# A change to a kernel

A Trainium2 kernel in raw Bass. Each change is traced through the code before it is run; then its result is given, and at the end why.

## The inputs

From the reference program:

~~~python
D_MODEL = 1024
BATCH = 1
SEQ = 512
DEPTH = 1
GRID_W = 64
CTX_LEN = 256
HEAD_DIM = 64
BRANCH_W = 256
N_BRANCH = 4
A_HQ = 4
A_HKV = 2
C_HQ = 4
C_HKV = 2
WINDOW = 128
Q_BLOCK = 128
F_GROUPS = 4
F_GROUP_W = 64
G_HEADS = 4
G_DK = 64
G_DV = 64
G_CHUNK = 32
N_EXPERTS = 16
N_GROUPS = 4
EXPERTS_PER_GROUP = N_EXPERTS // N_GROUPS
TOP_K = 2
D_EXPERT = 256
ROPE_THETA = 10000.0
EPS = 1e-6
MOD_CHUNKS = 6
IN_WIDTHS = (
    A_HQ * HEAD_DIM, A_HKV * HEAD_DIM, A_HKV * HEAD_DIM,
    F_GROUPS * F_GROUP_W,
    C_HQ * HEAD_DIM, C_HKV * HEAD_DIM, C_HKV * HEAD_DIM,
    G_HEADS * G_DK, G_HEADS * G_DK, G_HEADS * G_DK,
    G_HEADS * G_DV, G_HEADS * G_DV,
    N_BRANCH * D_MODEL,
)
IN_SPLITS = tuple(int(v) for v in np.cumsum(IN_WIDTHS)[:-1])
IN_COLS = int(sum(IN_WIDTHS))
kernel_name = 'hybrid_gated_branch_dit_trunk'
_drawn_inputs = setup_inputs
def setup_inputs(seed: int = 0) -> dict:
    key = jax.random.key(seed)
    ks = jax.random.split(key, 24)
    f32 = jnp.float32
    def nrm(k, shape, fan_in, gain=1.0):
        return jax.random.normal(k, shape, f32) * (gain * fan_in ** -0.5)
    def gain_vec(k, shape):
        return 1.0 + 0.05 * jax.random.normal(k, shape, f32)
    return {
        'x': jax.random.normal(ks[0], (BATCH, SEQ, D_MODEL), f32),
        'c': jax.random.normal(ks[1], (BATCH, D_MODEL), f32),
        'ctx': jax.random.normal(ks[2], (BATCH, CTX_LEN, D_MODEL), f32),
        'c_ctx': jax.random.normal(ks[3], (D_MODEL,), f32),
        'mod_w': nrm(ks[4], (DEPTH, D_MODEL, MOD_CHUNKS * D_MODEL), D_MODEL, 0.5),
        'mod_b': 0.01 * jax.random.normal(ks[5], (DEPTH, MOD_CHUNKS * D_MODEL), f32),
        'norm1_g': gain_vec(ks[6], (DEPTH, D_MODEL)),
        'norm2_g': gain_vec(ks[7], (DEPTH, D_MODEL)),
        'w_in': nrm(ks[8], (DEPTH, D_MODEL, IN_COLS), D_MODEL),
        'qnorm_a': gain_vec(ks[9], (DEPTH, HEAD_DIM)),
        'knorm_a': gain_vec(ks[10], (DEPTH, HEAD_DIM)),
        'qnorm_c': gain_vec(ks[11], (DEPTH, HEAD_DIM)),
        'knorm_c': gain_vec(ks[12], (DEPTH, HEAD_DIM)),
        'sink_c': 0.5 * jax.random.normal(ks[13], (DEPTH, C_HQ), f32),
        'hgrn_lb_logits': 0.5 * jax.random.normal(ks[14], (2, DEPTH, G_HEADS * G_DK), f32),
        'hgrn_onorm_g': gain_vec(ks[15], (DEPTH, G_DV)),
        'w_branch': nrm(ks[16], (DEPTH, N_BRANCH, BRANCH_W, D_MODEL), BRANCH_W),
        'w_out': nrm(ks[17], (DEPTH, D_MODEL, D_MODEL), D_MODEL),
        'router_w': nrm(ks[18], (D_MODEL, N_EXPERTS), D_MODEL),
        'router_b': 0.01 * jax.random.normal(ks[19], (N_EXPERTS,), f32),
        'moe_w1': nrm(ks[20], (DEPTH, N_EXPERTS, D_MODEL, D_EXPERT), D_MODEL),
        'moe_w3': nrm(ks[21], (DEPTH, N_EXPERTS, D_MODEL, D_EXPERT), D_MODEL),
        'moe_w2': nrm(ks[22], (DEPTH, N_EXPERTS, D_EXPERT, D_MODEL), D_EXPERT),
    }
def setup_inputs(seed=0):
    import zlib
    import numpy as np
    out = dict(_drawn_inputs(seed))
    spreads = {}
    factors = {'ctx': 3.568,
     'qnorm_a': 7.944,
     'knorm_a': 8.0,
     'qnorm_c': 7.936,
     'knorm_c': 7.038,
     'sink_c': 8.0,
     'hgrn_onorm_g': 4.815}
    for name, (base, spread) in spreads.items():
        noise = np.random.default_rng([zlib.crc32(name.encode()), seed]).standard_normal(out[name].shape)
        drawn = base * np.exp(spread * noise) if base else spread * noise
        out[name] = jnp.asarray(drawn.astype(out[name].dtype))
    for name, factor in factors.items():
        out[name] = (out[name] * factor).astype(out[name].dtype)
    return out
~~~

## The kernel

This version passes the check below. Parts that the changes do not touch are left out, as marked.

~~~python
from contextlib import ExitStack
import numpy as np
import concourse.bass as bass
from concourse import mybir
ALU = mybir.AluOpType
ACT = mybir.ActivationFunctionType
AX = mybir.AxisListType
F32 = mybir.dt.float32
P = 128
D = 1024
KD = D // P
SEQ, CTX = 512, 256
XT, CT = SEQ // P, CTX // P
# ... lines 14 to 19 left out
NE, NG = 16, 4
FE = 256
# ... lines 22 to 26 left out
RING = 3
# ... lines 28 to 33 left out
EOFF = TOK + 2 * XT
TABW = EOFF + NE
# ... lines 36 to 45 stand in the diff
         + [("gate", 3, 0), ("gate", 3, 1), ("gate", 1, 0), ("gate", 1, 1)]
         + [("gate", 0, 0), ("gate", 0, 1), ("gate", 2, 0), ("gate", 2, 1), ("out", 0), ("out", 1)])
N_LOADS = len(LOADS)
GATE_ORDER = [3, 1, 0, 2]
def proj_groups():
    out = []
    for n, load in enumerate(LOADS):
        if load[0] != "in":
            continue
# ... lines 55 to 60 left out
def gate_steps():
    return [(b, half, j, LOADS.index(("gate", b, half))) for b in GATE_ORDER for half in range(2) for j in range(4)]
def gate_bank(g):
    if 7 <= g <= 24:
        return 6, 1
    return (0 if g % 2 else 6), 2
# ... lines 67 to 78 stand in the diff
    if br == 0:
        return list(range(NT)), 0
    return [4, 5] + list(range(max(0, t - 1), min(XT - 1, t + 1) + 1)), 256
def build(nc, A, out):
    ctx = ExitStack()
    with ctx:
        def sb(name, shape):
            return ctx.enter_context(nc.sbuf_tensor(name, shape, F32))
        def sem(name):
            return ctx.enter_context(nc.semaphore(name))
# ... lines 89 to 91 left out
        cols = sb("cols", [P, 80])
# ... lines 93 to 95 left out
        modc = sb("modc", [P, 48, 2])
        A1 = sb("A1", [P, KD, 2])
        A2 = sb("A2", [P, KD])
# ... lines 99 to 103 left out
        rw = sb("rw", [P, KD, NE])
        stat = sb("stat", [P, 64])
        mhalf = sb("mhalf", [P, 12])
        edec = sb("edec", [P, NT, 4, NCH])
        gate = sb("gate", [P, XT, NE])
        gate_of = sb("gate_of", [P, NE])
# ... lines 110 to 115 stand in the diff
            n = int(np.prod(shape))
            v = arena[:, at:at + n]
# ... lines 118 to 123 left out
        R_YT, R_QK, R_V, R_G = 27648, 31744, 36352, 37888
        ring = region(R_RING, RING, KD + 2, CW)
        hT = region(R_HT, KD, SEQ)
        hcT = region(R_HC, KD, CTX)
        xin = region(R1, NT, D)
# ... lines 129 to 169 left out
        m2bc = region(R1, D)
        mcast = region(R1 + 1024, KD, P)
        junk = region(R1 + 4096, D)
        m5bc = region(R1 + 5120, D)
        xr = region(R_QK, XT, D)
        xn2 = region(R_YT, XT, D)
        h2T = hT
        hg = region(R_HT, 2, D)
        hgT = region(R_HT + 2048, KD, P)
        PICKS = 4
        pick = region(R_HT + 3072, PICKS * XT * P // 2).bitcast(mybir.dt.bfloat16).rearrange("p (a t n) -> p a t n", a=PICKS, t=XT)
        ys = region(R_YT, 2, D)
# ... lines 182 to 185 left out
        N_OUT = LOADS.index(("out", 0))
        at1 = [R_G] + [SLOT * ((N_OUT - 1 + i) % RING) for i in range(3)] + [R_G + 3 * WE, R_QK]
        w13 = [region(a, 2, KD, FE) for a in at1]
        w2 = [[region(a, D), region(b, D)] for a, b in
              ((R_G + 2 * WE, R_G + 2 * WE + D), (R1 + 2048, R1 + 3072), (2 * WE, SLOT + 2 * WE), (2 * SLOT + 2 * WE, R_V),
# ... lines 191 to 197 stand in the diff
        def const(name):
            i = TABLE.index(name) * P
            return tab[:, i:i + P]
        ident = const("ident")
        rows_in, table_in, small_in = sem("rows_in"), sem("table_in"), sem("small_in")
        x_in = [sem(f"x_in{t}") for t in range(NT)]
        ring_in = [sem(f"ring_in{i}") for i in range(RING)]
        ring_used = [sem(f"ring_used{i}") for i in range(RING)]
        mrow_mm, mrow_ready, mrowT = sem("mrow_mm"), sem("mrow_ready"), sem("mrowT")
# ... lines 207 to 214 stand in the diff
        xT_done, raw_act, raw_dve, hT_x, hT_c, modc_step = sem("xT_done"), sem("raw_act"), sem("raw_dve"), sem("hT_x"), sem("hT_c"), sem("modc_step")
        pj_mm, pj_done, qk_zero = sem("pj_mm"), sem("pj_done"), sem("qk_zero")
# ... lines 217 to 231 left out
        mod_ready, mcast_ready, mbc_mm, mbc_ready = sem("mod_ready"), sem("mcast_ready"), sem("mbc_mm"), sem("mbc_ready")
        wo_mm, wo_add, ssq2, xn2_done, x2T_mm, h2T_act, h2T_dve, masks_ready = (
            sem("wo_mm"), sem("wo_add"), sem("ssq2"), sem("xn2_done"), sem("x2T_mm"), sem("h2T_act"), sem("h2T_dve"), sem("masks_ready"))
# ... lines 235 to 241 left out
        h_mm, silu_ready, a_done, y_mm, ys_done = sem("h_mm"), sem("silu_ready"), sem("a_done"), sem("y_mm"), sem("ys_done")
# ... lines 243 to 254 left out
        def used_value(n):
            return n // RING + 1
# ... lines 257 to 278 left out
        def done(r):
            return NE * r + (STEPS - NE)
        def done_of_two(r):
            return (NE // 2) * r + (STEPS - NE) // 2
        def nth(r, i, o):
# ... lines 284 to 291 stand in the diff
        @block.sync
        def _(sp):
            mw = A["mod_w"][0].rearrange("(k p) c -> p k c", p=P)
            wi = A["w_in"][0].rearrange("(k p) c -> p k c", p=P)
            wo = A["w_out"][0].rearrange("(k p) c -> p k c", p=P)
            def load(n):
                if n >= RING:
                    sp.wait_ge(ring_used[n % RING], used_value(n - RING))
                what, c = LOADS[n][0], LOADS[n][1]
                dst, ready = ring[:, n % RING, 0:KD, :], ring_in[n % RING]
                if what == "gate":
                    half = LOADS[n][2]
                    at = GATE0 + c * D + half * CW
                    sp.dma_start(dst, wi[:, :, at:at + CW]).then_inc(ready, 16)
                    wbr = A["w_branch"][0, c][:, half * CW:(half + 1) * CW]
                    if c in (0, 2):
                        for a in range(2):
                            sp.dma_start(ring[a * HD:(a + 1) * HD, n % RING, KD:KD + 2, :],
                                         wbr[a * 2 * HD:(a + 1) * 2 * HD, :].rearrange("(j p) n -> p j n", j=2)).then_inc(ready, 16)
                    else:
                        sp.dma_start(ring[:, n % RING, KD:KD + 2, :], wbr.rearrange("(k p) n -> p k n", p=P)).then_inc(ready, 16)
# ... lines 313 to 317 left out
            sp.dma_start(rows[0:8, :], rowview(A["c"][0])).then_inc(rows_in, 16)
            sp.dma_start(rows[8:16, :], rowview(A["c_ctx"])).then_inc(rows_in, 16)
            sp.dma_start(rows[16:64, :], rowview(A["mod_b"][0])).then_inc(rows_in, 16)
            sp.dma_start(rows[64:72, :], rowview(A["norm1_g"][0])).then_inc(rows_in, 16)
            sp.dma_start(rows[72:80, :], rowview(A["norm2_g"][0])).then_inc(rows_in, 16)
            sp.dma_start(tab[:, 0:P], A["table"][:, 0:P]).then_inc(rows_in, 16)
            xs = A["x"][0].rearrange("(t p) d -> t p d", p=P)
            cs = A["ctx"][0].rearrange("(t p) d -> t p d", p=P)
# ... lines 326 to 335 left out
            sp.dma_start(tab[:, P:], A["table"][:, P:]).then_inc(table_in, 16)
            sp.dma_start(rope[:, :, :, :], A["rope"].rearrange("(t p) f -> p t f", p=P)
                         .rearrange("p t (a f) -> p t a f", a=2)).then_inc(small_in, 16)
            for i, name in enumerate(["qnorm_a", "knorm_a", "qnorm_c", "knorm_c"]):
                sp.dma_start(gain4[:, i], A[name].partition_broadcast(P).rearrange("q a d -> q (a d)")).then_inc(small_in, 16)
# ... lines 341 to 347 stand in the diff
            sp.dma_start(lb, A["hgrn_lb_logits"].partition_broadcast(P).rearrange("q a b d -> q (a b d)")).then_inc(small_in, 16)
            second_gate = LOADS.index(("gate", 3, 1))
# ... lines 350 to 352 left out
            for c in range(2):
                sp.dma_start(dftL[:, c], A["dft_long"][c, 0:HALF, 0:HALF + 1].rearrange("(s p) t -> p s t", p=P)).then_inc(dft_in, 16)
            sp.dma_start(dftM[0:1, :], A["dft_long"][0, HALF:HALF + 1, 0:HALF + 1]).then_inc(dft_in, 16)
# ... lines 356 to 359 left out
            def load_mod(m, half):
                if m:
                    sp.wait_ge(mod_used, 2 * (m - 1) + half + 1)
                k = slice(4 * half, 4 * half + 4)
# ... lines 364 to 369 left out
            sp.wait_ge(mod_used, 2 * MODS)
# ... lines 371 to 383 stand in the diff
            xds = xd.rearrange("(t p) d -> t p d", p=P)
            os = out[0].rearrange("(t p) d -> t p d", p=P)
            for t in range(XT):
# ... lines 387 to 405 stand in the diff
                    sp.wait_ge(y_mm, done(r) + max(c - 3, 0))
                    load_expert(c % 4, e)
            extra_rounds(sp, weights)
        @block.tensor
        def _(pe):
            def mm(o, l, r, start, stop):
                return nc.tensor.matmul(o, l, r, start=start, stop=stop, skip_group_check=True)
            def turn(o, i, n=P):
                return nc.tensor.transpose(o, i, ident[0:n, 0:n])
            pe.wait_ge(rows_in, 96)
            turn(ps[:, 0, 0:80], rows[0:80, :], 80).then_inc(rowsT, 1)
            def turn_x(t):
# ... lines 418 to 422 left out
                for k in range(KD):
                    last = turn(ps[:, first + k // 4, (k % 4) * P:(k % 4 + 1) * P], xin[:, t, k * P:(k + 1) * P])
                last.then_inc(xT_done, 1)
            def first_mod(i):
# ... lines 427 to 438 left out
                if i >= 2:
                    pe.wait_ge(mrow_mm, i + 1)
                    nc.tensor.sem_inc(ring_used[i - 2], 1)
# ... lines 442 to 461 left out
            def proj_first(g):
                n, c, kind, t = groups[g]
# ... lines 464 to 475 left out
            def proj(g):
                n, c, kind, t = groups[g]
# ... lines 478 to 484 left out
                lo, hi = {0: (256, 512), 2: (0, 256), 4: (0, 256)}.get(c, (0, 512)) if t >= XT else {1: (256, 512)}.get(c, (0, 512))
# ... lines 486 to 498 left out
                if g + 1 == len(groups) or groups[g + 1][0] != n:
                    pe.wait_ge(pj_mm, g + 1)
                    nc.tensor.sem_inc(ring_used[slot], 1)
# ... lines 502 to 576 left out
            def gate_rows(g, first, end):
# ... lines 578 to 580 left out
                if first == 0:
                    pe.wait_ge(ring_in[n % RING], ring_value(n))
# ... lines 583 to 593 left out
                if j == 3:
                    pe.wait_ge(gate_mm, g + 1)
                    nc.tensor.sem_inc(ring_used[n % RING], 1)
# ... lines 597 to 675 left out
            def scores(u):
                br, j, t = units[u]
                tiles, _ = unit_keys(br, t)
# ... lines 679 to 697 left out
            def turn_probs(u):
                br, j, t = units[u]
                tiles, _ = unit_keys(br, t)
# ... lines 701 to 705 left out
            def probs_v(u):
                br, j, t = units[u]
                tiles, _ = unit_keys(br, t)
# ... lines 709 to 743 left out
            def w_out(t):
                for half in range(2):
                    n, m = N_OUT + half, 2 * t + half
                    pe.wait_ge(ring_in[n % RING], ring_value(n))
# ... lines 748 to 754 left out
            def turn_x2(t):
                pe.wait_ge(xn2_done, t + 1)
# ... lines 757 to 776 left out
            for n in range(N_OUT, N_LOADS):
                nc.tensor.sem_inc(ring_used[n % RING], 1)
# ... lines 779 to 797 left out
            def turn_tokens(par):
                for k in range(KD):
                    last = turn(ps[:, k // 4, (k % 4) * P:(k % 4 + 1) * P], hg[:, par, k * P:(k + 1) * P])
                last.then_inc(hg_mm, 1)
            def hidden(parts, slots):
                for k in range(KD):
                    for (rows_of, c), q in zip(parts, slots):
                        last = mm(ps[rows_of, 2, :].rearrange("p (w f) -> p w f", w=2), hgT[:, k, rows_of], w13[q][:, :, k, :],
                                  k == 0, k == KD - 1)
                last.then_inc(h_mm, 1)
            def outputs(par, parts, slots):
                for half in range(2):
                    for f in range(2):
                        for (rows_of, c), q in zip(parts, slots):
                            last = mm(ps[rows_of, 4 + 2 * par + half, :], aT[:, f, rows_of], w2[q][f][:, half * 512:(half + 1) * 512],
                                      f == 0, f == 1)
                last.then_inc(y_mm, 1)
            def turn_hidden():
                for f in range(2):
                    last = turn(ps[:, 3, f * P:(f + 1) * P], a_tok[:, f * P:(f + 1) * P])
# ... lines 818 to 824 stand in the diff
                        pe.wait_ge(tokb_ready, f + 1)
                    else:
                        pe.wait_ge(tok_ready, f)
                    for s in range(first, first + count):
                        pe.wait_ge(pick_ready, s + 1)
                        picks(f, s, step_parts(s))
# ... lines 831 to 833 left out
                def outputs_step(s):
                    pe.wait_ge(aT_ready, s + 1)
# ... lines 836 to 848 stand in the diff
                    if s + 1 < len(TOKEN_GROUPS):
                        pick_group(s + 1)
                    if s + 1 < STEPS:
# ... lines 852 to 856 left out
                outputs_step(STEPS - 1)
            def experts(r):
                whole = [(slice(0, P), None)]
                pe.wait_ge(aT_ready, done(r))
                def pick_columns(first, count):
                    for c in range(first, first + count):
# ... lines 863 to 866 left out
                        picks(f, c, [(slice(0, P), c)])
                def turn_expert(i, o):
                    pe.wait_ge(hg_in[o % 2], 16 * nth_of_two(r, i, o))
                    turn_tokens(o % 2)
# ... lines 871 to 879 stand in the diff
                    if not is_last(i, o):
                        turn_expert(i, o + 1)
# ... lines 882 to 893 left out
        def _(act):
            A_ = nc.scalar.activation
            act.wait_ge(cols_ready, 1)
            A_(econd[:, :], cols[:, 0:16], ACT.Exp, scale=-1.0).then_inc(econd_ready, 1)
# ... lines 898 to 901 left out
            def sum_squares(t):
# ... lines 903 to 905 left out
                A_(gf[:, 0:2, :].rearrange("p a b -> p (a b)"), xin[:, t], ACT.Square,
                   accum_out=stat[:, t:t + 1]).then_inc(ssq_done, 1)
# ... lines 908 to 910 left out
            def modulate_ctx(k):
                A_(hcT[:, k, :], hcT[:, k, :], ACT.Identity, bias=modc[:, k, 1:2], scale=A1[:, k, 1:2]).then_inc(hT_c, 1)
# ... lines 913 to 938 left out
            def take(g):
                n, c, kind, t = groups[g]
                act.wait_ge(pj_mm, g + 1)
                B = ps[:, proj_bank(g), :]
                heads = lambda a, b: B[:, a:b].rearrange("p (h e) -> p h e", e=HD)
                def queries(first):
                    return copy(qk[:, t, first:first + 4, :].rearrange("p (a b) e -> p b a e", a=2),
                                B[:, 0:256].rearrange("p (b a e) -> p b a e", b=2, a=2))
                if c == 3:
                    last = A_(gf[:, t, :], B, ACT.Exp, scale=-1.0)
                elif c == 2:
                    if t < XT:
                        copy(gq[:, t], B[:, 256:512])
                        A_(egate[:, t], B[:, 256:512], ACT.Exp, scale=-1.0)
                    copy(qk[:, t, 10:12, :], heads(0, 128))
                    last = copy(v[:, t, 128:256], B[:, 128:256])
                elif c == 4:
                    if t < XT:
                        copy(gg[:, t], B[:, 256:512])
                        act.wait_ge(silu_q, 1)
                        A_(egate[:, t], B[:, 256:512], ACT.Exp, scale=-1.0)
                    last = copy(gv[:, t], B[:, 0:256])
                elif c == 0:
                    if t < XT:
                        queries(0)
                        copy(qk[:, t, 4:6, :], heads(256, 384))
                        last = copy(v[:, t, 0:128], B[:, 384:512])
                    else:
                        copy(qk[:, t, 4:6, :], heads(0, 128))
                        last = copy(v[:, t, 0:128], B[:, 128:256])
                elif kind == "feat":
                    last = copy(fuT[:, t, :], B)
                else:
                    last = queries(6)
                last.then_inc(pj_done, 1)
# ... lines 974 to 1010 left out
            def tanh(g):
# ... lines 1012 to 1014 left out
                A_(th[:, g % 2, :], ps[:, gate_bank(g)[0], :], ACT.Tanh, scale=0.5).then_inc(th_ready, 1)
# ... lines 1016 to 1045 left out
            def exp_scores(u):
                br, j, t = units[u]
                tiles, lo = unit_keys(br, t)
                w = len(tiles) * P
                for a in range(2):
# ... lines 1051 to 1056 left out
                    if br:
                        A_(stat[:, b3 + 2:b3 + 3], sink[:, h:h + 1], ACT.Exp, bias=stat[:, b3:b3 + 1])
                    A_(Pr[:, a, 0:w], S[:, lo:lo + w], ACT.Exp, bias=stat[:, b3:b3 + 1], scale=SCALE,
                       accum_out=stat[:, b3 + 1:b3 + 2]).then_inc(p_ready, 1)
            exp_scores(0)
            tanh(7)
            for u, (br, j, t) in enumerate(units):
# ... lines 1064 to 1074 left out
                    copy((m2bc, m5bc)[i], ps[:, 4:6, :].rearrange("p a b -> p (a b)")).then_inc(mbc_ready, 1)
            def modulate_x2(t):
# ... lines 1077 to 1084 stand in the diff
                    act.wait_ge(ssq2, t)
                A_(junk, xr[:, t], ACT.Square, accum_out=stat[:, 32 + t:33 + t]).then_inc(ssq2, 1)
# ... lines 1087 to 1089 left out
            act.wait_ge(rt_mm, XT)
            A_(rt[:, 0:64], ps[:, 4, 0:64], ACT.Exp, scale=-1.0).then_inc(rt_exp, 1)
# ... lines 1092 to 1098 stand in the diff
                modulate()
                for s in range(STEPS):
                    act.wait_ge(h_mm, s + 1)
                    A_(sl, ps[:, 2, 0:256], ACT.Silu).then_inc(silu_ready, 1)
                    if s + 1 < STEPS:
# ... lines 1104 to 1122 left out
        def _(dve):
            V = nc.vector
            steps = [0]
            def link(ins):
                steps[0] += 1
                ins.then_inc(dve_step, 1)
                dve.wait_ge(dve_step, steps[0])
# ... lines 1130 to 1135 left out
            V.tensor_copy(cols[:, :], ps[:, 0, 0:80]).then_inc(cols_ready, 1)
# ... lines 1137 to 1149 left out
            def normalise_x(t):
                dve.wait_ge(ssq_done, t + 1)
                rsqrt(stat[:, t:t + 1], stat[:, t:t + 1], 1.0 / D)
                V.tensor_scalar(xin[:, t], xin[:, t], stat[:, t:t + 1], None, ALU.mult).then_inc(xn_done, 1)
# ... lines 1154 to 1165 left out
            def modulate_x(k):
                V.tensor_scalar(hT[:, k, :], hT[:, k, :], A1[:, k, 0:1], modc[:, k, 0:1], ALU.mult, ALU.add).then_inc(hT_x, 1)
# ... lines 1168 to 1184 left out
            dve.wait_ge(small_in, 160)
# ... lines 1186 to 1339 left out
            def softmax(u):
                br, j, t = units[u]
                tiles, lo = unit_keys(br, t)
                w = len(tiles) * P
                dve.wait_ge(sc_done, u + 1)
                for a in range(2):
# ... lines 1346 to 1352 left out
                    link(V.tensor_reduce(stat[:, b3:b3 + 1], S[:, lo:lo + w], AX.X, ALU.max))
                    if br:
                        link(V.tensor_scalar(stat[:, b3:b3 + 1], stat[:, b3:b3 + 1], SCALE, sink[:, h:h + 1], ALU.mult, ALU.max))
                        V.tensor_scalar(stat[:, b3:b3 + 1], stat[:, b3:b3 + 1], -1.0, None, ALU.mult).then_inc(neg_ready, 1)
                    else:
                        V.tensor_scalar(stat[:, b3:b3 + 1], stat[:, b3:b3 + 1], -SCALE, None, ALU.mult).then_inc(neg_ready, 1)
                for a in range(2):
                    b3 = 8 + 4 * ((2 * u + a) % 4)
                    dve.wait_ge(p_ready, 2 * u + a + 1)
                    if br:
                        link(V.tensor_tensor(stat[:, b3 + 1:b3 + 2], stat[:, b3 + 1:b3 + 2], stat[:, b3 + 2:b3 + 3], ALU.add))
                    link(V.reciprocal(stat[:, b3 + 3:b3 + 4], stat[:, b3 + 1:b3 + 2]))
                    V.tensor_scalar(Pr[:, a, 0:w], Pr[:, a, 0:w], stat[:, b3 + 3:b3 + 4], None, ALU.mult).then_inc(ps_ready, 1)
            softmax(0)
            gated(7)
            for u in range(NU):
                pt_copy(u)
                if u + 1 < NU:
                    softmax(u + 1)
                mod_partial(u // 2, u % 2)
# ... lines 1373 to 1379 stand in the diff
                if g == 27:
                    dve.wait_ge(mbc_mm, 1)
                    dve.wait_ge(mbc_ready, 1)
# ... lines 1383 to 1388 stand in the diff
                cut = slice(half * 512, (half + 1) * 512)
                if m >= 2:
                    dve.wait_ge(wo_add, m - 1)
                link(V.tensor_tensor(gtmp[:, m % 2, :], ps[:, 2 + m % 2, :], m2bc[:, cut], ALU.mult))
                V.tensor_tensor(xr[:, t, cut], xr[:, t, cut], gtmp[:, m % 2, :], ALU.add).then_inc(wo_add, 1)
            def modulate_x2(t):
# ... lines 1395 to 1408 stand in the diff
            def rank(o, x, n, work):
                g, eqm = (rt[:, work + a * 256:work + a * 256 + n * 16].rearrange("p (n e j) -> p n e j", e=4, j=4) for a in range(2))
# ... lines 1411 to 1413 left out
                V.tensor_tensor(g, xj, xe, ALU.is_gt)
# ... lines 1415 to 1420 left out
            V.tensor_scalar(tokg[:, :, :, 1:2], place_of[:, :, :, 1:2].broadcast_to([P, XT, NE, 1]), -float(NOBODY), None, ALU.add)
            dve.wait_ge(rt_exp, 1)
            sc, bi, sel = rt[:, 0:64], rt[:, 64:128], rt[:, 128:192]
# ... lines 1424 to 1442 left out
            tE = lambda a: a.rearrange("p (t e) -> p t e", t=XT)
# ... lines 1444 to 1447 left out
            def split_gates(x, first, count):
                hi, mid = tokg[:, :, first:first + count, 2], tokg[:, :, first:first + count, 3]
# ... lines 1450 to 1463 left out
            def make_first_picks(first, count):
                for s in range(first, first + count):
                    if s >= PICKS:
                        dve.wait_ge(pick_mm, s + 1 - PICKS)
                    for rows_of, c in step_parts(s):
                        x = tE(posm)[:, :, c:c + 1] if c < KNOWN else tE(posP)[:, :, c:c + 1]
                        last = one_hot(pick[:, s % PICKS, :, rows_of], x, rows_of.stop - rows_of.start)
                    last.then_inc(pick_ready, 1)
            tok_sum = rt[:, 600:604]
            def take(f, count, got, first, ready):
                V.tensor_reduce(tok_sum[:, 0:count], got[:, :, 0:2], AX.X, ALU.add).then_inc(tok_step, 1)
                V.tensor_reduce(gate_of[:, first:first + count], got[:, :, 2:5], AX.X, ALU.add).then_inc(gate_take, 1)
                dve.wait_ge(tok_step, ready)
                V.tensor_scalar(tok_of[:, first:first + count], tok_sum[:, 0:count], float(NOBODY), None, ALU.add).then_inc(tok_ready, 1)
                dve.wait_ge(tok_ready, ready)
            def take_first_tokens(f):
                first, count = TOKEN_GROUPS[f]
                dve.wait_ge(pick_mm, first + count)
                got = ps[:, (7 if f else 3), 5 * first:5 * (first + count)].rearrange("p (e c) -> p e c", c=5)
                take(f, count, got, first, f + 1)
            key, order_of, key2, column = (rt[:, a:a + FREE] for a in (1536, 1824, 1568, 1584))
            wide = [P, FREE, FREE]
            compare = rt[:, 1840:1840 + FREE * FREE].rearrange("p (e j) -> p e j", e=FREE)
            chosen = rt[:, 784:784 + FREE * FREE].rearrange("p (c e) -> p c e", c=FREE)
            small64, eidf = rt[:, 482:498], rt[:, 468:468 + FREE]
            def order_by_count():
                link(V.scalar_tensor_tensor(key, total[:, KNOWN:NE], 64.0, erow, ALU.mult, ALU.add))
# ... lines 1491 to 1497 stand in the diff
                link(V.tensor_tensor(chosen, const("iota")[:, 0:FREE].unsqueeze(2).broadcast_to(wide),
# ... lines 1499 to 1501 left out
                V.tensor_copy(eid, eidf).then_inc(sort_ready, 1)
            def permute(o, x):
                work = rt[:, 1040:1040 + XT * FREE * FREE].rearrange("p (t c e) -> p t c e", t=XT, c=FREE)
                for t in range(XT):
                    last = V.tensor_tensor(work[:, t], chosen, x[:, t:t + 1, KNOWN:NE].broadcast_to(wide), ALU.mult)
# ... lines 1507 to 1514 stand in the diff
                    link(V.tensor_scalar(nmax[:, m:m + 1], nmax[:, 0:1], CAP * m + 0.5, None, ALU.is_gt))
                link(V.tensor_reduce(nmax[:, 0:1], nmax[:, 1:4], AX.X, ALU.add))
# ... lines 1517 to 1524 stand in the diff
                V.scalar_tensor_tensor(ys[:, par], ps[:, bank:bank + 2, :].rearrange("p b n -> p (b n)"),
                                       gate_of[:, e:e + 1], m5bc, ALU.mult, ALU.mult).then_inc(ys_done, 1)
# ... lines 1527 to 1533 stand in the diff
                permute(tE(posP)[:, :, KNOWN:NE], tE(posm))
                link(V.tensor_copy(tE(posP)[:, :, 0:KNOWN], tE(posm)[:, :, 0:KNOWN]))
                dve.wait_ge(hg_mm, 1)
                modulate()
                permute(gateP.rearrange("p (t e) -> p t e", t=XT), gate[:, :, :])
                split_gates(gateP.rearrange("p (t e) -> p t e", t=XT), KNOWN, FREE)
                make_first_picks(*TOKEN_GROUPS[1])
                dve.wait_ge(xs_done, 16 * XT)
                V.sem_inc(ys_done, 2)
                def scale_step(s):
                    dve.wait_ge(y_mm, s + 1)
# ... lines 1545 to 1547 left out
                    scale(s % 2, s)
                for s in range(STEPS):
                    dve.wait_ge(silu_ready, s + 1)
                    hidden()
                    if s + 1 < STEPS:
                        dve.wait_ge(hg_mm, s + 2)
                        modulate()
                    if s + 1 < len(TOKEN_GROUPS):
                        take_first_tokens(s + 1)
                    if s >= 1:
                        scale_step(s - 1)
                    if s + 2 < len(TOKEN_GROUPS):
# ... lines 1560 to 1566 stand in the diff
                    dve.wait_ge(hg_in[par], 16 * done_of_two(r))
                    dve.wait_ge(ys_out[par], 16 * done_of_two(r))
                V.tensor_scalar(posP, posP, -float(CAP), None, ALU.add).then_inc(shift_done, 1)
                dve.wait_ge(shift_done, r)
                def make_picks(first, count):
                    for c in range(first, first + count):
                        dve.wait_ge(pick_mm, done(r) + (c + 1 - PICKS))
                        one_hot(pick[:, c % PICKS], tE(posP)[:, :, c:c + 1], P).then_inc(pick_ready, 1)
                def take_tokens(f):
                    dve.wait_ge(pick_mm, done(r) + 4 * (f + 1))
                    got = ps[:, (7 if f else 3), 20 * f:20 * f + 20].rearrange("p (e c) -> p e c", c=5)
                    take(f, 4, got, 4 * f, 4 * r + (f + 1))
                def scale_outputs(i, o):
                    dve.wait_ge(y_mm, nth(r, i, o))
                    dve.wait_ge(ys_out[o % 2], 16 * (nth_of_two(r, i, o) - 1))
                    scale(o % 2, 4 * i + o)
# ... lines 1583 to 1602 left out
        def _(pool):
            G = nc.gpsimd
            steps = [0]
            def link(ins):
                steps[0] += 1
                ins.then_inc(pool_step, 1)
                pool.wait_ge(pool_step, steps[0])
# ... lines 1610 to 1621 left out
            pool.wait_ge(small_in, 160)
# ... lines 1623 to 1646 left out
            G.tensor_copy(masks[:, 0], const("before"))
# ... lines 1648 to 1658 left out
            def first_experts():
# ... lines 1660 to 1675 left out
                for par in range(2):
                    pool.wait_ge(ys_out[par], 16 * (STEPS // 2))
# ... lines 1678 to 1701 left out
    same = s // CH == t // CH
# ... lines 1703 to 1732 left out
def kernel(**inputs):
# ... lines 1734 to 1741 left out
    for key, a in arrays.items():
        args[key[3:]] = nc.dram_tensor(key, a.shape, mybir.dt.from_np(a.dtype), kind="ExternalInput").ap()
# ... lines 1744 to 1747 left out
~~~

## The check

Each version is built for the chip and then run in the instruction-level simulator with its race detector on. The run must end, and the outputs must be finite and agree with the reference within bounds. A version can fail by a data race, a semaphore race, a deadlock, NaN or inf, wrong values, a read of memory that it has not written, or a refusal by the build. The simulator fills memory that was never written with NaN and refuses most reads of bytes that still belong to an earlier tile. The race detector takes semaphore waits and drains, with what follows from them, as order. Queue order serves between TensorE's matmuls and transposes, except in the row-tile case below; on another engine it does not order a compute instruction's write after an earlier compute instruction's read, whatever the distance. It also counts as data races, when nothing orders them, two engines on one PSUM bank and 32-partition quadrant, reads included; two matmuls from different row tiles of one tiling mode into one bank and quadrant; and two Pool instructions in which different Q7 cores both read or both write the same 16 partitions, the cores being counted from each operand's start partition. A wait on an engine's compute instruction covers its earlier compute instructions. Most reads of SBUF or PSUM bytes last written under another tensor's name are refused, padding included.

## Change 1, to the kernel above

~~~diff
--- before.py
+++ after.py
@@ -36,10 +36,12 @@
 CAP = P
 HALF_CAP = P // 2
 NOBODY = 4096
-KNOWN = 2
-SINGLE = 8
-STEPS = SINGLE + (NE - SINGLE) // 2
+KNOWN = 4
 FREE = NE - KNOWN
+FREE_SINGLE = FREE // 2
+STEP_COLUMNS = [[0], [1], [2, 12], [3, 13], [4], [5], [6], [10, 14], [7], [8], [11, 15], [9]]
+STEPS = len(STEP_COLUMNS)
+HALVED = [(2, 4), (10, 16)]
 SLOTS = 6
 TOKEN_GROUPS = [(0, 2), (2, 4), (6, 4), (10, 2)]
 LOADS = ([("mod", 1), ("mod", 3), ("in", 3), ("in", 2), ("in", 4), ("in", 0), ("in", 1)]
@@ -67,12 +69,24 @@
 def attention_units():
     return [(0, j, t) for j in range(2) for t in range(XT)] + [(2, j, t) for j in range(2) for t in range(XT)]
 def step_parts(s):
-    if s < SINGLE:
-        return [(slice(0, P), s)]
-    return [(slice(0, HALF_CAP), s), (slice(HALF_CAP, P), s + (NE - SINGLE) // 2)]
-LOAD_COLUMNS = [c for s in range(STEPS) for _, c in step_parts(s)]
-def load_step(n):
-    return n if n < SINGLE else SINGLE + (n - SINGLE) // 2
+    columns = STEP_COLUMNS[s]
+    if len(columns) == 1:
+        return [(slice(0, P), columns[0])]
+    return [(slice(0, HALF_CAP), columns[0]), (slice(HALF_CAP, P), columns[1])]
+def load_plan():
+    plan, free, turns = [], [(q, 0) for q in range(SLOTS)], [0] * SLOTS
+    for s, columns in enumerate(STEP_COLUMNS):
+        for c in columns:
+            if not free:
+                raise ValueError("no buffer")
+            q, after = free.pop(0)
+            turns[q] += 1
+            plan.append((c, q, turns[q], after))
+        free += [(q, s + 1) for c in columns for c2, q, _, _ in plan if c2 == c]
+    return plan, turns
+LOAD_PLAN, SLOT_TURNS = load_plan()
+SLOT_OF = {c: q for c, q, _, _ in LOAD_PLAN}
+TURN_OF = {c: turn for c, _, turn, _ in LOAD_PLAN}
 def token_group(s):
     return max(f for f, (first, _) in enumerate(TOKEN_GROUPS) if first <= s)
 def unit_keys(br, t):
@@ -110,6 +124,8 @@
         tokg = ctx.enter_context(nc.sbuf_tensor("tokg", [P, XT, NE, 5], mybir.dt.bfloat16))
         tok_of = ctx.enter_context(nc.sbuf_tensor("tok_of", [P, NE], mybir.dt.int32))
         extra = ctx.enter_context(nc.sbuf_tensor("extra", [P, 1], mybir.dt.int32))
+        modd = nc.dram_tensor("modd", (2, D), F32, kind="Internal").ap()
+        scale2, shift2 = cols[:, 0:KD], cols[:, KD:2 * KD]
         xd = nc.dram_tensor("xd", (SEQ, D), F32, kind="Internal").ap()
         arena = sb("arena", [P, 49152])
         def region(at, *shape):
@@ -191,7 +207,7 @@
                (R_G + 5 * WE, R1 + D), (R1, R1 + 4 * D))]
         rt = region(R_HC, 2048)
         masks = region(R_HC + 1280, P).bitcast(mybir.dt.bfloat16).rearrange("p (a n) -> p a n", a=2)
-        posP, gateP = rt[:, 320:384], rt[:, 980:1036]
+        posP, gateP = rt[:, 320:384], rt[:, 980:980 + XT * FREE]
         eid = rt[:, 384:384 + FREE].bitcast(mybir.dt.int32)
         selb = region(R_HC + 1408, XT * NE // 2).bitcast(mybir.dt.bfloat16)
         ps = ctx.enter_context(nc.psum_tensor("ps", [P, 8, 512], F32))
@@ -207,8 +223,8 @@
         macc_ready, macc_mm = sem("macc_ready"), sem("macc_mm")
         mod_in, mod_used = [sem("mod_in0"), sem("mod_in1")], sem("mod_used")
         dft_in, wb_in, xr_in, out_done = sem("dft_in"), sem("wb_in"), sem("xr_in"), sem("out_done")
-        moe_in = [sem(f"moe_in{q}") for q in range(SLOTS)]
-        sort_step, sort_ready = sem("sort_step"), sem("sort_ready")
+        w13_in, w2_in = [sem(f"w13_in{q}") for q in range(SLOTS)], [sem(f"w2_in{q}") for q in range(SLOTS)]
+        sort_ready, mod_out, mod_back = sem("sort_ready"), sem("mod_out"), sem("mod_back")
         rowsT, cols_ready, econd_ready, cond_ready = sem("rowsT"), sem("cols_ready"), sem("econd_ready"), sem("cond_ready")
         a1_ready, ssq_done, xn_done = sem("a1_ready"), sem("ssq_done"), sem("xn_done")
         early_in, first_half_in = [sem("early_in0"), sem("early_in1")], sem("first_half_in")
@@ -284,8 +300,8 @@
             return done(r) + 4 * i + o + 1
         def nth_of_two(r, i, o):
             return done_of_two(r) + 2 * i + (o // 2 + 1)
-        def nth_load(r, i):
-            return 4 * r + i
+        def nth_load(r, i, q):
+            return 4 * r + i + (SLOT_TURNS[q] - 3)
         def state_slot(i):
             return i - 7 if i >= 8 else (17 if i % 2 else 0)
         block = ctx.enter_context(nc.Block())
@@ -341,7 +357,7 @@
             sp.dma_start(onorm[:, :], A["hgrn_onorm_g"].partition_broadcast(P).rearrange("q a d -> q (a d)")).then_inc(small_in, 16)
             sp.dma_start(sink[:, :], A["sink_c"].partition_broadcast(P).rearrange("q a d -> q (a d)")).then_inc(small_in, 16)
             sp.dma_start(rbias[:, :], A["router_b"].partition_broadcast(P)).then_inc(small_in, 16)
-            sp.dma_start(rw[:, :, :], A["router_w"].rearrange("(k p) e -> p k e", p=P)).then_inc(small_in, 16)
+            sp.dma_start(rw[:, :, :], A["router_w"].rearrange("(p k) e -> p k e", k=KD)).then_inc(small_in, 16)
             for n in range(3, 5):
                 load(n)
             sp.wait_ge(xT_done, NT)
@@ -371,13 +387,19 @@
             sp.dma_start(xr, A["x"][0].rearrange("(t p) d -> p t d", p=P)).then_inc(xr_in, 16)
             def load_expert(q, e):
                 e = bass.ds(e, 1)
-                sp.dma_start(w13[q][:, 0], A["moe_w1"][0, e].rearrange("e (k p) f -> p (e k) f", p=P)).then_inc(moe_in[q], 16)
-                sp.dma_start(w13[q][:, 1], A["moe_w3"][0, e].rearrange("e (k p) f -> p (e k) f", p=P)).then_inc(moe_in[q], 16)
+                sp.dma_start(w13[q][:, 0], A["moe_w1"][0, e].rearrange("e (p k) f -> p (e k) f", k=KD)).then_inc(w13_in[q], 16)
+                sp.dma_start(w13[q][:, 1], A["moe_w3"][0, e].rearrange("e (p k) f -> p (e k) f", k=KD)).then_inc(w13_in[q], 16)
                 for f in range(2):
-                    sp.dma_start(w2[q][f], A["moe_w2"][0, e, f * P:(f + 1) * P].rearrange("e p d -> p (e d)")).then_inc(moe_in[q], 16)
+                    sp.dma_start(w2[q][f], A["moe_w2"][0, e, f * P:(f + 1) * P].rearrange("e p d -> p (e d)")).then_inc(w2_in[q], 16)
             sp.wait_ge(y_copied, NU)
             load(N_OUT)
+            sp.wait_ge(mod_ready, 1)
+            for a, x in enumerate((A2[:, :], modc[:, 3 * KD:4 * KD, 0])):
+                sp.dma_start(modd[a].rearrange("(k p) -> p k", p=P), x, allow_slow_non_contiguous=True).then_inc(mod_out, 16)
             load_expert(0, 0)
+            sp.wait_ge(mod_out, 32)
+            for a, x in enumerate((scale2, shift2)):
+                sp.dma_start(x, modd[a].rearrange("(p k) -> p k", k=KD)).then_inc(mod_back, 16)
             load(N_OUT + 1)
             sp.wait_ge(ring_used[(N_OUT - 1) % RING], used_value(N_OUT - 1))
             load_expert(1, 1)
@@ -387,19 +409,23 @@
                 sp.wait_ge(xn2_done, t + 1)
                 sp.dma_start(xds[t], xn2[:, t]).then_inc(xs_done, 16)
                 sp.dma_start(os[t], xr[:, t]).then_inc(out_done, 16)
+                if t == XT - 2:
+                    for m in range(N_OUT, N_LOADS):
+                        sp.wait_ge(ring_used[m % RING], used_value(m))
+                    load_expert(2, 2)
+            load_expert(3, 3)
             def expert_of(c):
                 return c if c < KNOWN else sp.value_load(eid[0:1, c - KNOWN:c - KNOWN + 1], min_val=KNOWN, max_val=NE - 1)
             sp.wait_ge(sort_ready, 1)
-            for n in range(KNOWN, NE):
-                if n == KNOWN:
-                    for m in range(N_OUT, N_LOADS):
-                        sp.wait_ge(ring_used[m % RING], used_value(m))
-                if n == SLOTS - 1:
+            for c, q, turn, after in LOAD_PLAN:
+                if c < KNOWN:
+                    continue
+                if q == SLOTS - 1 and turn == 1:
                     sp.wait_ge(out_done, 16 * XT)
-                e = expert_of(LOAD_COLUMNS[n])
-                if n >= SLOTS:
-                    sp.wait_ge(y_mm, load_step(n - SLOTS) + 1)
-                load_expert(n % SLOTS, e)
+                e = expert_of(c)
+                if after:
+                    sp.wait_ge(y_mm, after)
+                load_expert(q, e)
             def weights(r):
                 for c in range(NE):
                     e = expert_of(c)
@@ -818,7 +844,7 @@
                 last.then_inc(a_mm, 1)
             def first_experts():
                 def slots_of(s):
-                    return [LOAD_COLUMNS.index(c) % SLOTS for _, c in step_parts(s)]
+                    return [SLOT_OF[c] for c in STEP_COLUMNS[s]]
                 def pick_group(f):
                     first, count = TOKEN_GROUPS[f]
                     if f < 2:
@@ -836,13 +862,14 @@
                     pe.wait_ge(ys_done, s + 1)
                     if s == 1:
                         pe.wait_ge(tok_ready, len(TOKEN_GROUPS))
+                    for c in STEP_COLUMNS[s]:
+                        pe.wait_ge(w2_in[SLOT_OF[c]], 32 * TURN_OF[c])
                     outputs(s % 2, step_parts(s), slots_of(s))
                 pick_group(0)
                 turn_step(0)
                 for s in range(STEPS):
-                    for _, c in step_parts(s):
-                        n = LOAD_COLUMNS.index(c)
-                        pe.wait_ge(moe_in[n % SLOTS], 64 * (n // SLOTS + 1))
+                    for c in STEP_COLUMNS[s]:
+                        pe.wait_ge(w13_in[SLOT_OF[c]], 32 * TURN_OF[c])
                     pe.wait_ge(hgT_act, s + 1)
                     pe.wait_ge(hgT_dve, s + 1)
                     hidden(step_parts(s), slots_of(s))
@@ -871,9 +898,10 @@
                 def outputs_expert(i, o):
                     pe.wait_ge(aT_ready, nth(r, i, o))
                     pe.wait_ge(ys_done, nth(r, i, o))
+                    pe.wait_ge(w2_in[o % 4], 32 * nth_load(r, i + o // 4, o % 4))
                     outputs(o % 2, whole, [o % 4])
                 def step(i, o):
-                    pe.wait_ge(moe_in[o % 4], 64 * nth_load(r, i + o // 4))
+                    pe.wait_ge(w13_in[o % 4], 32 * nth_load(r, i + o // 4, o % 4))
                     pe.wait_ge(hgT_act, nth(r, i, o))
                     pe.wait_ge(hgT_dve, nth(r, i, o))
                     hidden(whole, [o % 4])
@@ -1077,8 +1105,9 @@
                 act.wait_ge(x2T_mm, t + 1)
                 for k in range(KD // 2):
                     last = A_(h2T[:, k, t * P:(t + 1) * P], ps[:, (0, 6)[t % 2], k * P:(k + 1) * P], ACT.Identity,
-                              bias=modc[:, 3 * KD + k, 0:1], scale=A2[:, k:k + 1])
+                              bias=shift2[:, k:k + 1], scale=scale2[:, k:k + 1])
                 last.then_inc(h2T_act, 1)
+            act.wait_ge(mod_back, 32)
             for t in range(XT):
                 act.wait_ge(wo_add, 2 * t + 2)
                 if t:
@@ -1092,7 +1121,7 @@
             def modulate():
                 for k in range(KD // 2):
                     last = A_(hgT[:, k, :], ps[:, 0, k * P:(k + 1) * P], ACT.Identity,
-                              bias=modc[:, 3 * KD + k, 0:1], scale=A2[:, k:k + 1])
+                              bias=shift2[:, k:k + 1], scale=scale2[:, k:k + 1])
                 last.then_inc(hgT_act, 1)
             def first_experts():
                 act.wait_ge(hg_mm, 1)
@@ -1373,7 +1402,8 @@
                 gated(8 + u)
             dve.wait_ge(macc_mm, 8)
             link(V.tensor_tensor(modc[:, 16:48, 0:1], ps[:, 5, 0:32].unsqueeze(2), cols[:, 32:64].unsqueeze(2), ALU.add))
-            link(V.scalar_tensor_tensor(A2[:, :], modc[:, 32:40, 0], 1.0, cols[:, 72:80], ALU.add, ALU.mult))
+            V.scalar_tensor_tensor(A2[:, :], modc[:, 32:40, 0], 1.0, cols[:, 72:80], ALU.add, ALU.mult).then_inc(mod_ready, 1)
+            dve.wait_ge(mod_ready, 1)
             dve.wait_ge(y_copied, NU)
             V.tensor_scalar(mcast, modc[:, 16:24, 0:1].broadcast_to([P, KD, P]), 0.5, None, ALU.mult).then_inc(mcast_ready, 1)
             for g in range(24, 32):
@@ -1383,6 +1413,7 @@
                     V.tensor_copy(mcast, modc[:, 40:48, 0:1].broadcast_to([P, KD, P])).then_inc(mcast_ready, 1)
                 gated(g)
             dve.wait_ge(xr_in, 16)
+            dve.wait_ge(mod_back, 32)
             def residual(m):
                 t, half = m // 2, m % 2
                 dve.wait_ge(wo_mm, m + 1)
@@ -1395,14 +1426,15 @@
                 dve.wait_ge(x2T_mm, t + 1)
                 for k in range(KD // 2, KD):
                     last = V.tensor_scalar(h2T[:, k, t * P:(t + 1) * P], ps[:, (1, 7)[t % 2], (k - 4) * P:(k - 3) * P],
-                                           A2[:, k:k + 1], modc[:, 3 * KD + k, 0:1], ALU.mult, ALU.add)
+                                           scale2[:, k:k + 1], shift2[:, k:k + 1], ALU.mult, ALU.add)
                 last.then_inc(h2T_dve, 1)
             for t in range(XT):
                 residual(2 * t)
                 residual(2 * t + 1)
                 dve.wait_ge(ssq2, t + 1)
                 rsqrt(stat[:, 32 + t:33 + t], stat[:, 32 + t:33 + t], 1.0 / D)
-                V.tensor_scalar(xn2[:, t], xr[:, t], stat[:, 32 + t:33 + t], None, ALU.mult).then_inc(xn2_done, 1)
+                V.tensor_scalar(xn2[:, t].rearrange("p (k n) -> p k n", k=KD), xr[:, t].rearrange("p (n k) -> p k n", k=KD),
+                                stat[:, 32 + t:33 + t], None, ALU.mult).then_inc(xn2_done, 1)
                 if t:
                     modulate_x2(t - 1)
             modulate_x2(XT - 1)
@@ -1491,7 +1523,7 @@
                 link(V.tensor_tensor(compare, key.unsqueeze(1).broadcast_to(wide), key.unsqueeze(2).broadcast_to(wide), ALU.is_gt))
                 link(V.tensor_reduce(order_of, compare, AX.X, ALU.add))
             def place_columns():
-                bound = SINGLE - KNOWN - 0.5
+                bound = FREE_SINGLE - 0.5
                 link(V.scalar_tensor_tensor(key2, order_of, bound, erow, ALU.is_gt, ALU.add))
                 link(V.tensor_tensor(compare, key2.unsqueeze(1).broadcast_to(wide), key2.unsqueeze(2).broadcast_to(wide), ALU.is_le))
                 link(V.tensor_reduce(column, compare, AX.X, ALU.add))
@@ -1507,8 +1539,9 @@
                 link(last)
                 link(V.tensor_reduce(o, work, AX.X, ALU.add))
             def count_rounds():
-                V.memset(small64[:, 0:KNOWN], 0.0)
-                link(V.tensor_scalar(small64[:, KNOWN:NE], order_of, SINGLE - KNOWN - 0.5, float(CAP - HALF_CAP), ALU.is_gt, ALU.mult))
+                V.memset(small64[:, 0:HALVED[0][0]], 0.0)
+                V.memset(small64[:, HALVED[0][0]:KNOWN], float(CAP - HALF_CAP))
+                link(V.tensor_scalar(small64[:, KNOWN:NE], order_of, FREE_SINGLE - 0.5, float(CAP - HALF_CAP), ALU.is_gt, ALU.mult))
                 link(V.tensor_tensor(small64, small64, total, ALU.add))
                 link(V.tensor_reduce(nmax[:, 0:1], small64, AX.X, ALU.max))
                 for m in range(1, 4):
@@ -1517,8 +1550,8 @@
                 V.tensor_copy(extra[:, :], nmax[:, 0:1]).then_inc(route_ready, 1)
             def modulate():
                 for k in range(KD // 2, KD):
-                    last = V.tensor_scalar(hgT[:, k, :], ps[:, 1, (k - 4) * P:(k - 3) * P], A2[:, k:k + 1],
-                                           modc[:, 3 * KD + k, 0:1], ALU.mult, ALU.add)
+                    last = V.tensor_scalar(hgT[:, k, :], ps[:, 1, (k - 4) * P:(k - 3) * P], scale2[:, k:k + 1],
+                                           shift2[:, k:k + 1], ALU.mult, ALU.add)
                 last.then_inc(hgT_dve, 1)
             def scale(par, e):
                 bank = 4 + 2 * par
@@ -1527,7 +1560,7 @@
             def hidden():
                 V.tensor_tensor(a_tok, sl, ps[:, 2, 256:512], ALU.mult).then_inc(a_done, 1)
             def first_experts():
-                make_first_picks(0, KNOWN)
+                make_first_picks(*TOKEN_GROUPS[0])
                 order_by_count()
                 take_first_tokens(0)
                 place_columns()
@@ -1560,7 +1593,8 @@
                         make_first_picks(*TOKEN_GROUPS[s + 2])
                     if s + 2 == len(TOKEN_GROUPS):
                         count_rounds()
-                        link(V.tensor_scalar(tE(posP)[:, :, SINGLE:NE], tE(posP)[:, :, SINGLE:NE], float(CAP - HALF_CAP), None, ALU.add))
+                        for lo, hi in HALVED:
+                            link(V.tensor_scalar(tE(posP)[:, :, lo:hi], tE(posP)[:, :, lo:hi], float(CAP - HALF_CAP), None, ALU.add))
                 scale_step(STEPS - 1)
             def experts(r):
                 for par in range(2):
~~~

### Trace

1. Hunks in order.
- Constants: `KNOWN` 2→4, `FREE` 12, `STEP_COLUMNS`, `HALVED` replace `SINGLE`.
- `step_parts` and `load_plan` replace the arithmetic on steps and slots.
- `modd` (DRAM) is added; `scale2`, `shift2` are views of `cols` 0:8 and 8:16.
- `gateP` is sized by `FREE`.
- `moe_in` splits into `w13_in`, `w2_in`; `sort_step` goes; `mod_out`, `mod_back` come.
- `nth_load` takes q.
- `rw`, `moe_w1` and `moe_w3` load as `(p k)`.
- SP: the `modd` round trip, early `load_expert(2, 2)` and `load_expert(3, 3)`, and a loop over `LOAD_PLAN`.
- PE: slots from `SLOT_OF`, waits from `TURN_OF`, in both step loops.
- ACT and DVE: `scale2`/`shift2` replace `A2`/`modc`; `xn2` is written with its columns regrouped.
- DVE: bounds from `FREE_SINGLE`, `count_rounds`, and the `HALVED` shift.

2. Feature order. `xn2[:, t]` viewed `(k n)` takes `xr` viewed `(n k)`: position k*128+n gets feature 8n+k. After the block transpose, block k partition n holds feature 8n+k. `rw` as `(p k)` puts row 8p+k at [p, k], and `moe_w1`, `moe_w3` do the same. Gathered rows come from `xds[t]`, a copy of `xn2`, so they carry the same order. The contraction matches.

3. Scale and shift. `modd[a]` is written as `(k p)`, so address 128k+p gets `A2[p, k]`, feature 128k+p. It is read as `(p k)`, so `scale2[p, k]` is feature 8p+k, matching step 2. Store before load: `sp.wait_ge(mod_out, 32)` is the full count of two DMAs. Load before use: ACT `act.wait_ge(mod_back, 32)`, DVE `dve.wait_ge(mod_back, 32)`. Do the new bytes kill live data? Columns 0:16 of `cols` are printed as read by the early `A_(econd[:, :], cols[:, 0:16], ...)`; 32:64 and 72:80 lie elsewhere. Any other reader of 0:16 is in left-out lines. The store waits for `mod_ready` ≥ 1, incremented on the A2 instruction, which follows the linked write of `modc`. Any use of `mod_ready` beyond these and DVE's own wait would be in left-out lines.

4. Does the new SP wait block anything? DVE raises `mod_ready` before `dve.wait_ge(y_copied, NU)`, needing `macc_mm` 8, and all mod loads were issued earlier on SP. DVE waits for `mod_back` only before `residual`. No cycle shows here.

5. Scratch with FREE = 12: `gateP` 980:1028, `chosen` 784:928, `key` 1536:1548, `key2` 1568:1580, `column` 1584:1596, `order_of` 1824:1836, `compare` 1840:1984. `permute`'s work covers 1040:1616; it overlaps `key`, `key2` and `column`, which `place_columns` has finished with, and misses `order_of`, which `count_rounds` still needs. That ordering holds by the links.

6. Columns. `order_of` above 5.5 marks the six smaller free experts, which rank into columns 10 to 15; 4 to 9 are full. `STEP_COLUMNS` gives halves to 2, 3 and 10..15, eight halves in four steps plus eight singles: 16 columns, 12 steps. `HALVED` and `small64` agree. The shift is made at s = 2, after group 3's picks at s = 1. `step_parts` and `TOKEN_GROUPS` cover steps 0..11 consistently, and columns 0 to 3 take `posm`, which needs no permutation.

7. `load_plan` by hand. Free starts as slots 0..5.
- s0: c0→q0.
- s1: c1→q1; free is then 2, 3, 4, 5, 0, 1.
- s2, `[2, 12]`: c2→q2, c12→q3, both turn 1, after 0.
- s3, `[3, 13]`: c3→q4, c13→q5.
- s4: c4→q0, turn 2, after 1. s5: c5→q1, after 2. s6: c6→q2, after 3.
- s7: c10→q3, after 3; c14→q4, turn 2, after 4.
- s8: c7→q5, after 4. s9: c8→q0. s10: c11→q1, c15→q2. s11: c9→q3, turn 3.

Turns are 3, 3, 3, 3, 2, 2. Hence `SLOT_TURNS[q] - 3` is 0 for q below 4 and the extra rounds start at turn 4 as intended.

8. Do the fixed early loads agree with that plan? `load_expert(0, 0)`, `(1, 1)` and `(2, 2)` do: q0, q1, q2. `load_expert(3, 3)` does not: the plan has `SLOT_OF[3]` = 4 and gives slot 3 to column 12. The loop then runs `if c < KNOWN: continue`, so column 3 is never loaded into slot 4. The first pass that is not skipped is c = 12, q = 3, turn = 1, after = 0. `if after:` is false, and `q == SLOTS - 1` is false, so the code goes straight to `load_expert(3, e)`.

9. What orders the two loads of slot 3? SP issues expert 3 into `w13[3]` and `w2[3]`, then `sp.wait_ge(sort_ready, 1)`, reads `eid`, and issues column 12's expert into the same bytes. `sort_ready` comes from DVE's copy of `eid`, which depends on routing, not on the DMA into slot 3. SP does not wait for `w13_in[3]` or `w2_in[3]`, and PE first waits for them at step 2. The Trainium skill, on DMA engines, says that DMAs through one engine or queue are not ordered in their writes and that only the full completion count is. So two DMA writes of the same SBUF bytes have no order between them. That stands on every schedule: a write-write race on slot 3, both halves of `w13` and both `w2` pieces.

10. The same slip at the semaphores. PE step 2 waits for `w13_in[3]` ≥ 32 for column 12. Expert 3's two DMAs supply 32 and column 12's supply another 32, so the wait can be met by either pair or a mix. That is a semaphore fault as well, but it is reached at step 2's `hidden`, after the second load has been issued.

11. And the missing load. At step 3 PE waits for `w13_in[SLOT_OF[3]]`, that is `w13_in[4]` ≥ 32. The first load into slot 4 is c14, behind `sp.wait_ge(y_mm, 4)`. `y_mm` = 4 needs the outputs of step 3, whose hidden product PE is still waiting to start. SP stands at or before that wait, PE at step 3: neither moves. If nothing stopped the run earlier, it would hang there.

12. Remaining places. `place_columns` and `permute` take shapes from `FREE`; the definition of `erow` and the tail of `place_columns` are left out. The new memset over `small64[:, 2:4]` is followed by a linked instruction before the sum reads it. `ring_used` waits precede `load_expert(2, 2)`, and PE's increments there do not wait for SP's later stores in any printed line.

13. Forecast. One mismatch, `load_expert(3, 3)` against `SLOT_OF[3]` = 4, brings three faults. In time the unordered second DMA write of slot 3 comes first, at the head of the plan loop; the ambiguous wait follows at step 2 and the hang at step 3. All are certain. With the race detector on, the data race should be what stops the run; the hang is the alternative should races be reported only at the end.

Verdict before the run: it fails with a data race (chance of passing: 3 in 100).

### Result

The version failed with a data race.

~~~text
RaceCondition: Single-core race (core 0)
WRITE(arena) without proper synchronization with prior op WRITE(arena) that updates w13_in3 to 16, but this WRITE only waited on w13_in3 >= 0. Both are SDMA packets (numbered per (queue, engine) ring, over the whole run, in the order their producers registered them): prior is packets on HWDGE queue of SP (qSPDynamicHW) engines 0,1,2,3,4,5,6,7,8,9,10,11,12,13,14,15 (#99 on engine 0); current is packets on HWDGE queue of SP (qSPDynamicHW) engines 0,1,2,3,4,5,6,7,8,9,10,11,12,13,14,15 (#103 on engine 0): same ring (engine 0), but no packet from #99 up to (not including) #103 carries DMB or WB, an [cut]
Prior Instruction I-193 :  SP DMACopy out=[dt.float32@arena_set+5120:[[49152, 128], [1, 2048]]] in=[dt.float32@in_moe_w1_set+786432:[[2048, 128], [1, 2048]]] queue=qSPDynamicHW mode=Copy oob_is_err=True cce_op=AluOpType.bypass single_packet=False ant_dge_precooked=True  update:S[w13_in3]+=16
Current Instruction I-211 :  SP DMACopy out=[dt.float32@arena_set+5120:[[49152, 128], [1, 2048]], R64[SP_bcreg0_lo:SP_bcreg0_hi]] in=[dt.float32@in_moe_w1_set:R[SP_tmp_209][[2048, 128], [1, 2048]], R64[SP_bcreg0_lo:SP_bcreg0_hi]] queue=qSPDynamicHW mode=Copy oob_is_err=True cce_op=AluOpType.bypass single_packet=False ant_dge_precooked=True  update:S[w13_in3]+=16
~~~

## Trying a fix

Steps 8 and 9 found this fault. I-193 (#99) is the `moe_w1` write of `load_expert(3, 3)`, source offset 786432 = 3 * 262144; I-211 (#103) is column 12's write at the same arena offset 5120. Slot `SLOT_OF[3]`, which is 4, must receive expert 3; no other early load mismatches.

~~~diff
--- before.py
+++ after.py
@@ -414,5 +414,5 @@
                         sp.wait_ge(ring_used[m % RING], used_value(m))
                     load_expert(2, 2)
-            load_expert(3, 3)
+            load_expert(SLOT_OF[3], 3)
             def expert_of(c):
                 return c if c < KNOWN else sp.value_load(eid[0:1, c - KNOWN:c - KNOWN + 1], min_val=KNOWN, max_val=NE - 1)
~~~

Slot 3 then has one first load, column 12, and slot 4 has column 3 as turn 1 and column 14 as turn 2, so the race, the mixed count and the hang go together. The new risk is slot 4's bytes being written before `sort_ready`. The wait for `xn2_done` 4 covers the residuals and, through `ssq2`, ACT's copies of `m2bc` and `m5bc`, hence likely the reads of `mcast`. Left-out regions near `R_G + 3 * WE` remain a moderate risk. Chance of passing: 81 in 100.

The patched version passed the check.

The pass confirms that one first load per slot clears the race and that the run ends, so the hang of step 11 is gone too. The patch cures the fault, adds no wait and keeps both early loads. The safety of slot 4's bytes before `sort_ready` rested partly on left-out lines; the simulator accepts it, but the patched version was not run on a chip. Making `load_plan` reserve slots 0 to 3 for columns 0 to 3 should also mend it.

## Why change 1 failed

The deciding rule is in the Trainium skill's page on DMA: two DMA writes to the same bytes need a wait for the first one's full completion between them, and sharing a ring does not order them. The wait may be indirect, as when PE waits for a load and SP then waits for PE's later work.

Before the change the early loads took slots 0 and 1, the loop began at `n = KNOWN`, and each reuse of a slot from `n >= SLOTS` on waited for `y_mm`. No slot got a second load without a wait.

A chip would be harmed: the writes are unordered, and slot 4 never receives expert 3 before PE needs it (not run).

The trace in hindsight. Step 8 decided it, by comparing the fixed `load_expert(3, 3)` with `SLOT_OF[3]` = 4; step 9 supplied the rule. Step 1's line on PE is too wide: only `first_experts` takes slots from `SLOT_OF` and waits from `TURN_OF`, while `experts(r)` keeps `o % 4` and `nth_load`. The recount of step 7 agrees: turns 3, 3, 3, 3, 2, 2.

One clause of step 10, "after the second load has been issued", has no printed wait between PE and SP behind it, so it was a guess. Expert 3's own 32 could meet PE's wait earlier.

The hang in step 11 recounts correctly, but the failing run stopped before it.

Step 5's list of what `permute`'s work overlaps is incomplete: 1040:1616 also covers `masks` at 1280:1408 and `selb` at 1408:1440. The work of the old `FREE` = 14, 1040:1824, covered them too.

Steps 3, 5 and 12 leaned on left-out lines. The patched version's pass settles, in the simulator, the `cols` reuse that step 3 left open.

To carry over. When a computed buffer plan replaces fixed indices, compare every load still written with a literal slot against the plan's entry for that item, and follow the first planned load of each slot for a wait on the earlier one.
